# A change to a kernel

A Trainium2 kernel in raw Bass. Each change is traced through the code before it is run; then its result is given, and at the end why.

## The inputs

From the reference program:

~~~python
D_MODEL = 2048
BATCH = 1
SEQ = 256
DEPTH = 1
N_META = 16
D_ATTN = D_MODEL // 2
N_HEADS_SB = 16
HEAD_DIM_SB = D_ATTN // N_HEADS_SB
D_POOL = D_MODEL // 4
POOL_WINDOWS = (2, 4, 8, 16)
N_POOL_GROUPS = len(POOL_WINDOWS)
POOL_GROUP_DIM = D_POOL // N_POOL_GROUPS
D_CONV = D_MODEL // 4
CONV_WIDTH = 31
D_MIX = D_ATTN + D_POOL + D_CONV
D_IN_PROJ = 3 * D_ATTN + D_POOL + 2 * D_CONV
D_FF = ((8 * D_MODEL + 3 * 256 - 1) // (3 * 256)) * 256
BLOCK_Q = 128
EPS = 1e-6
kernel_name = "hybrid_stickbreak_pool_conformer_trunk"
_drawn_inputs = setup_inputs
def setup_inputs(seed: int = 0) -> dict:
    key = jax.random.key(seed)
    ks = jax.random.split(key, 20)
    f32 = jnp.float32
    def nrm(k, shape, scale):
        return jax.random.normal(k, shape, f32) * scale
    def gain(k, shape):
        return 1.0 + 0.05 * jax.random.normal(k, shape, f32)
    return {
        "x": nrm(ks[0], (BATCH, SEQ, D_MODEL), 1.0),
        "meta_tokens": nrm(ks[1], (N_META, D_MODEL), 1.0),
        "pre_mix_g": gain(ks[2], (DEPTH, D_MODEL)),
        "w_in": nrm(ks[3], (DEPTH, D_MODEL, D_IN_PROJ), D_MODEL ** -0.5),
        "w_pool": nrm(ks[4], (DEPTH, N_POOL_GROUPS, POOL_GROUP_DIM, POOL_GROUP_DIM), POOL_GROUP_DIM ** -0.5),
        "pool_scale": gain(ks[5], (DEPTH, D_POOL)),
        "w_dw": nrm(ks[6], (DEPTH, CONV_WIDTH, D_CONV), CONV_WIDTH ** -0.5),
        "b_dw": nrm(ks[7], (DEPTH, D_CONV), 0.02),
        "conv_ln_g": gain(ks[8], (DEPTH, D_CONV)),
        "conv_ln_b": nrm(ks[9], (DEPTH, D_CONV), 0.02),
        "w_pw": nrm(ks[10], (DEPTH, D_CONV, D_CONV), D_CONV ** -0.5),
        "mix_out_g": gain(ks[11], (DEPTH, D_MIX)),
        "w_out": nrm(ks[12], (DEPTH, D_MIX, D_MODEL), D_MIX ** -0.5),
        "post_mix_g": gain(ks[13], (DEPTH, D_MODEL)),
        "pre_ffn_g": gain(ks[14], (DEPTH, D_MODEL)),
        "w_gate": nrm(ks[15], (DEPTH, D_MODEL, D_FF), D_MODEL ** -0.5),
        "w_up": nrm(ks[16], (DEPTH, D_MODEL, D_FF), D_MODEL ** -0.5),
        "w_down": nrm(ks[17], (DEPTH, D_FF, D_MODEL), D_FF ** -0.5),
        "post_ffn_g": gain(ks[18], (DEPTH, D_MODEL)),
    }
def setup_inputs(seed=0):
    import zlib
    import numpy as np
    out = dict(_drawn_inputs(seed))
    spreads = {}
    factors = {'pool_scale': 2.684, 'b_dw': 3.513, 'conv_ln_b': 7.02}
    for name, (base, spread) in spreads.items():
        noise = np.random.default_rng([zlib.crc32(name.encode()), seed]).standard_normal(out[name].shape)
        drawn = base * np.exp(spread * noise) if base else spread * noise
        out[name] = __import__('jax').numpy.asarray(drawn.astype(out[name].dtype))
    for name, factor in factors.items():
        out[name] = (out[name] * factor).astype(out[name].dtype)
    return out
~~~

## The kernel

This version passes the check below. Parts that the changes do not touch are left out, as marked.

~~~python
from contextlib import ExitStack
import concourse.bass as bass
from concourse import mybir
F32 = mybir.dt.float32
F32R = mybir.dt.float32r
ALU = mybir.AluOpType
ACT = mybir.ActivationFunctionType
AX = mybir.AxisListType
P = 128
EPS = 1e-6
NEG = -1e30
WSLOTS = 4
CK = 4
BLK = 256
DCOLS = 512
LAG = 3
WARM_LOAD, WARM_SUM, WARM_ROWS, WARM_FFN = 5, 2, 10, 23
def build_trunk(nc, x, meta, pre_mix_g, w_in, w_pool, pool_scale, w_dw, b_dw, conv_ln_g, conv_ln_b, w_pw,
                mix_out_g, w_out, post_mix_g, pre_ffn_g, w_gate, w_up, w_down, post_ffn_g, out):
    _, SEQ, D = x.shape
    META = meta.shape[0]
    TOK = META + SEQ
    NQ = SEQ // P
    KT = D // P
    TAPS, DC = w_dw.shape[1], w_dw.shape[2]
    NPG, PG = w_pool.shape[1], w_pool.shape[2]
    DP = NPG * PG
    DA = D - DP - DC
    DH = 64
    FF = w_gate.shape[2]
    FT = FF // P
    CT = DC // P
    PT = DP // P
    KPAD = 3 * P
    GROUPS = DA // BLK
    HPG = BLK // DH
    assert NQ == 2 and P < TOK - P and TOK <= KPAD and PG == P
    Q_CONV = 0
    Q_POOL = Q_CONV + 4 * CK
    Q_ATT = Q_POOL + 2 * CK
    PER_G = 3 * CK
    Q_OUT = Q_ATT + GROUPS * PER_G
    FIRST = 5
    NOB = D // BLK
    Q_FFN = Q_OUT + NOB * CK
    NFB = FF // BLK
    Q_DOWN = Q_FFN + 2 * CK * NFB
    DN = D // DCOLS
    DCH = FT
    SC = (Q_ATT + PER_G)
    C_POOL, C_A, C_GATE = 3 * DA, 3 * DA + DP, 3 * DA + DP + DC
    def pair_at(n):
        g, h = n // HPG, n % HPG
        if g == GROUPS - 1:
            return Q_OUT + 1 + 4 * (h // 2)
        return SC + PER_G * g + 1 + 4 * (h // 2)
    NH = GROUPS * HPG
    PAIRS = NH // 2
    PAIR_AT = {pair_at(n): n // 2 for n in range(0, NH, 2)}
    SUMS, VALUES, NEAR = 3, 4, 2
    VT_AT = {SC + PER_G * g - 1: g for g in range(GROUPS)}
    Q_TAPS = Q_POOL + CK
    TAP_FROM = 3 * CK
    POOL_AT = Q_POOL + 2 * CK + LAG + 1
    TAP_ORDER = [(w, t) for pair in range(CT // 2) for w in range(TAPS) for t in (2 * pair, 2 * pair + 1)]
    TAPS_AT, n_taps = {}, 0
    for q in range(TAP_FROM, SC + PER_G + 4):
        many = 0 if q in (POOL_AT, POOL_AT + 1, pair_at(2) + SUMS + NEAR - 1) else 1 if q - NEAR in PAIR_AT else 2 if q + 1 - SUMS - NEAR in PAIR_AT else 4
        TAPS_AT[q] = range(n_taps, min(n_taps + many, len(TAP_ORDER)))
        n_taps = TAPS_AT[q].stop
    assert n_taps == len(TAP_ORDER)
    VEC_AT = CK
    HALF, QUART = D // 2, D // 4
    MSEG = P // META
    XBANKS = 6
    PE_MIX = Q_POOL + 12
    PE_SSP = Q_POOL + 16
    PE_LNM = Q_TAPS + TAPS - 1
    PE_LNV = PE_LNM + 4
    PE_PW = PE_LNV + 9
    PE_SSC = PE_PW + 6
    PE_SSA = Q_OUT + 13
    X_AGAIN = Q_OUT + 14
    OUT_K = KT // 2
    SIDE_G = DN_OUT = D // DCOLS
    OUT_G = 2 * DN_OUT
    OC = OUT_K // 2
    KT0 = {True: DA // P, False: 0}
    pool_bank = [0, 5]
    OUT_PIECES = [[slice(0, D // 2), slice(D // 2, D)],
                  [slice(0, D // 2), slice(D // 2, 3 * D // 4), slice(3 * D // 4, 7 * D // 8), slice(7 * D // 8, D)]]
    LAST = 4
    WIDE = 2 * DCOLS
    DW = D // WIDE
    NFG = FF // DCOLS
    NG = NFG + DW
    SEVEN_F, SEVEN_U = (0, 1, 2, 3), (11, 12, 13, 14, 15, 16, 17, 18, 19)
    SUM_AT = {4: 11, 10: 12, 12: 13, 18: 14, 22: 15, 24: 16, 28: 17, 32: 18, 36: 19}
    SUM_NO = {d: i for i, d in enumerate(SUM_AT.values())}
    F_SUM_AT = {10: 0, 12: 1, 13: 2, 14: 3}
    WITH_SPARE, WITH_SLOTS = range(1, 10), range(1, 9)
    ROUND = ["PPPPPPPP"] + ["PZPZPZZP" if g in WITH_SPARE else "PPZPZPZP" for g in range(1, NFG)] + ["PPPPZPPZPPZPPZPZPZPZPP", "PPPZPZPZPZPZPZPZPZPZPP"]
    BEGIN = [Q_FFN + KT * g for g in range(NFG)] + [Q_DOWN + FT * n for n in range(DW)]
    END = Q_DOWN + DW * FT
    def in_turn(g):
        sevens = list(SEVEN_F if g < NFG else SEVEN_U)[:ROUND[g].count("Z")]
        plain = sorted((d for d in range(len(ROUND[g])) if d not in sevens), key=lambda d: g < NFG or d not in SEVEN_U)
        return [(sevens if c == "Z" else plain).pop(0) for c in ROUND[g]]
    TURNS = [in_turn(g) for g in range(NG)]
    SEVENS = [(g, d) for g in range(NG) for d, c in zip(TURNS[g], ROUND[g]) if c == "Z"]
    SEVEN_NO = {gd: z for z, gd in enumerate(SEVENS)}
    SEVENS_TO = [sum(1 for k, _ in SEVENS if k <= g) for g in range(NG)]
    FOLD = [2 * ROUND[g].rindex("Z") + 1 if "Z" in ROUND[g] else -1 for g in range(NG)]
    QUARTERS = [(0, 0), (0, 1), (1, 0), (1, 1)]
    INNER_AT = 5
    FOLDS_F = len(QUARTERS) * (NFG - 1)
    assert DW == 2 and ROUND[NG - 1].endswith("P" * (LAST // 2)) and all(d in SUM_NO for d in SEVEN_U)
    def place_of(q):
        g = max(g for g in range(NG) if BEGIN[g] <= q)
        ch = q - BEGIN[g]
        return g, ch, TURNS[g][ch // 2]
    IN_PRODUCT = {BEGIN[g] + 3: g for g in WITH_SPARE}
    IN_FOLD = {BEGIN[g + 1] + 1: g for g in WITH_SPARE}
    BY_POOL = sorted([*IN_PRODUCT, *IN_FOLD])
    POOL_NO = {q: i for i, q in enumerate(BY_POOL)}
    def lo_by_dve(q):
        return q + 1 - sum(1 for a in BY_POOL if a <= q)
    def buffers_of(z):
        g, d = SEVENS[z]
        return (z - SEVENS_TO[g - 1] + 1) % 2 if g in WITH_SPARE else 0
    def before_in_buffers(z):
        return max((y for y in range(z) if buffers_of(y) == buffers_of(z)), default=None)
    RSLOTS = WSLOTS + 2
    RAW_AT, RAW_BEFORE, RAW_COUNT = {}, {}, {}
    last_in = {r: Q_FFN - WSLOTS + r for r in range(WSLOTS)}
    counts = {r: 16 * (Q_FFN // WSLOTS) if r < WSLOTS else 0 for r in range(RSLOTS)}
    for q in range(Q_FFN, END):
        if q % 2 == 0:
            last_in.update({r: last_in.get(r, -1) for r in range(WSLOTS, RSLOTS)})
            roomy = place_of(q)[0] in WITH_SLOTS
            at = min(range(0, RSLOTS if roomy else WSLOTS, 2), key=lambda r: last_in[r])
        r = at + q % 2
        counts[r] += 32 if place_of(q)[0] < NFG else 16
        RAW_AT[q], RAW_BEFORE[q], RAW_COUNT[q] = r, last_in[r], counts[r]
        last_in[r] = q
    assert Q_FFN % WSLOTS == 0
    def raw_at(q):
        return q % WSLOTS if q < Q_FFN else RAW_AT[q]
    def landed(q):
        return 16 * (q // WSLOTS + 1) if q < Q_FFN else RAW_COUNT[q]
    with ExitStack() as ctx:
        top = [(nc.sbuf_base + 63) // 64 * 64]
        def place(nbytes):
            at = top[0]
            top[0] += nbytes
            return at
        def sb_at(name, shape, dt, at):
            return nc.alloc_sbuf_tensor_at(name, shape, dt, offset=at)
        CE = CK * BLK
        CST = 640
        raw = sb_at("raw", [P, WSLOTS, CE], F32, place(4 * WSLOTS * CE))
        w_hi = sb_at("w_hi", [P, WSLOTS, CE], F32R, place(4 * WSLOTS * CE))
        w_lo = sb_at("w_lo", [P, WSLOTS, CE], F32R, place(4 * WSLOTS * CE))
        a_in = place(4 * KT * 2 * TOK)
        u = sb_at("u", [P, KT, 2, TOK], F32R, a_in)
        uf = sb_at("uf", [P, KT, 2, SEQ], F32R, a_in)
        gmix = sb_at("gmix", [P, D], F32, a_in + 4 * (KT * 2 * TOK - D))
        gbc = sb_at("gbc", [P, D], F32, a_in)
        a_acc, a_sums = a_in + 4 * D, a_in + 4 * D + 4 * NQ * WIDE
        f_acc = [sb_at("f_acc0", [P, NQ, WIDE], F32, a_acc), sb_at("f_acc1", [P, NQ, WIDE], F32, a_sums)]
        IN_U = (a_in + 8 * KT * TOK - a_sums) // (24 * P)
        sums_u = sb_at("sums_u", [P, IN_U, 3, 2, P], F32R, a_sums)
        rows_d = f_acc[0][:, 0, 0:2 * SEQ].rearrange("p (k t) -> p k t", k=2)
        sums_d = f_acc[0][:, 0, 2 * SEQ:2 * SEQ + 4 * P].rearrange("p (s t) -> p s t", s=4)
        a_xt = place(4 * KT * SEQ)
        ysb = sb_at("ysb", [P, NQ, D], F32, a_xt)
        tx = sb_at("tx", [P, 4, DCOLS], F32, a_xt)
        t_lo = sb_at("t_lo", [P, 4, DCOLS], F32R, a_xt)
        t_hi = sb_at("t_hi", [P, 4, DCOLS], F32R, a_xt + 16 * DCOLS)
        a_inner = top[0] + 4 * KT * SEQ + 4 * CST
        a_spare = a_inner + 4 * 4 * max(WITH_SPARE) * 2 * SEQ
        tx2 = sb_at("tx2", [P, 4, DCOLS], F32, a_spare)
        t_lo2 = sb_at("t_lo2", [P, 4, DCOLS], F32R, a_spare)
        t_hi2 = sb_at("t_hi2", [P, 4, DCOLS], F32R, a_spare + 16 * DCOLS)
        sums_of, hi_of, lo_of = (tx, tx2), (t_hi, t_hi2), (t_lo, t_lo2)
        raw_x = sb_at("raw_x", [P, 2, CE], F32, a_inner + 4 * 4 * max(WITH_SLOTS) * 2 * SEQ)
        def raw_of(q):
            r = raw_at(q)
            return raw[:, r, :] if r < WSLOTS else raw_x[:, r - WSLOTS, :]
        def raw_pair(q):
            r = raw_at(q)
            return raw[:, r:r + 2, :] if r < WSLOTS else raw_x[:, :, :]
        rows_u = tx[:, 0, :].rearrange("p (k t) -> p k t", k=2)
        sums_w = tx[:, 1, :].rearrange("p (s t) -> p s t", s=4)
        xs = sb_at("xs", [P, NQ, D], F32, a_xt)
        diag = xs[:, 0, 0:NQ * P].rearrange("p (m t) -> p m t", m=NQ)
        a_y = place(4 * KT * SEQ)
        h2rows = sb_at("h2rows", [P, NQ, D], F32, a_y)
        sums_f = sb_at("sums_f", [P, len(SEVEN_F), 4, 2, P], F32R, a_y)
        gated = [sb_at("gated0", [P, DCOLS], F32, a_in + 4 * KT * 2 * SEQ), sb_at("gated1", [P, DCOLS], F32, a_inner + 4 * FT * 2 * SEQ)]
        assert 4 * DCOLS <= 8 * KT * (TOK - SEQ)
        sums_y = sb_at("sums_y", [P, max(len(SEVEN_U) - IN_U, 1), 3, 2, P], F32R, a_y)
        assert 32 * P * len(SEVEN_F) <= 4 * KT * SEQ and 24 * P * (len(SEVEN_U) - IN_U) <= 4 * KT * SEQ
        side = sb_at("side", [P, KT * SEQ], F32, a_y)
        a_c = place(4 * CST)
        cst = sb_at("cst", [P, CST], F32, a_c)
        cst_r = sb_at("cst_r", [P, CST], F32R, a_c)
        a_ff = place(4 * FT * 2 * SEQ)
        place(4 * DCOLS)
        assert a_inner == a_ff and a_spare + 32 * DCOLS <= a_ff + 4 * FT * 2 * SEQ
        ffn = sb_at("ffn", [P, FT, 2, SEQ], F32R, a_ff)
        AR = (FT - KT) * 2 * SEQ
        arena = sb_at("arena", [P, AR], F32, a_ff + 4 * KT * 2 * SEQ)
        arena_r = sb_at("arena_r", [P, AR], F32R, a_ff + 4 * KT * 2 * SEQ)
        assert top[0] <= nc.sbuf_usable_end
        def carve(tensor, at, *dims):
            n = 1
            for d in dims:
                n *= d
            ap = tensor[:, at:at + n]
            if len(dims) == 2:
                ap = ap.rearrange("p (a b) -> p a b", a=dims[0])
            if len(dims) == 3:
                ap = ap.rearrange("p (a b c) -> p a b c", a=dims[0], b=dims[1])
            return ap, at + n
        ident, c = carve(cst, 0, P)
        ones, c = carve(cst, c, P)
        NV = 3 * KT + PT + 3 * CT
        NB = NV - KT
        vec, c = carve(cst, c, NV)
        dw, c = carve(cst, c, TAPS * CT)
        eps, c = carve(cst, c, 1)
        ss0, c = carve(cst, c, 3)
        ssx, c = carve(cst, c, NQ, 2)
        ident_r, _ = carve(cst_r, c, P)
        blk, c = carve(cst, c, P)
        r0, c = carve(cst, c, 3)
        ssd, c = carve(cst, c, NQ, DN)
        sst, c = carve(cst, c, NQ)
        rd, c = carve(cst, c, NQ)
        ra, c = carve(cst, c, NQ)
        ssy, c = carve(cst, c, NQ, DN)
        ssr, c = carve(cst, c, NQ)
        r1, c = carve(cst, c, NQ)
        ssh, c = carve(cst, c, NQ)
        r2c, c = carve(cst, c, NQ)
        assert c <= CST
        V_PRE, V_MIX, V_FFN = 0, KT, 2 * KT
        V_PS, V_BDW = 3 * KT, 3 * KT + PT
        V_LNG, V_LNB = V_BDW + CT, V_BDW + 2 * CT
        wpw, c = carve(side, 0, CT, DC)
        wpl, c = carve(side, c, NPG, PG)
        sq4, c = carve(side, c, CT, SEQ)
        xmt = sq4[:, 0, :].rearrange("p (k t) -> p k t", k=KT)
        xmg = sq4[:, 1, :].rearrange("p (k t) -> p k t", k=KT)
        acc_o, c = carve(side, c, SEQ)
        sq_o, c = carve(side, c, SEQ)
        assert c <= KT * SEQ
        GP = TAPS - 1
        SM = TOK - META + (TOK - P) + (TOK - 2 * P)
        S0, S1, S2 = 0, TOK - META, TOK - META + TOK - P
        glu, c = carve(arena, 0, CT, GP + TOK)
        xsm = arena[:, c:c + D // MSEG]
        cy, c = carve(arena, c, CT, SEQ)
        mf, c = carve(arena, c, CT, SEQ)
        mask, c = carve(arena, c, SM)
        negtri_r, _ = carve(arena_r, c, P)
        negtri, c = carve(arena, c, P)
        negones_r, _ = carve(arena_r, c, P)
# ... lines 270 to 305 left out
        ps = ctx.enter_context(nc.psum_tensor("ps", [P, 8, 512], F32))
        def sem(name):
            return ctx.enter_context(nc.semaphore(name))
# ... lines 309 to 347 left out
        t_made, t_hi_done, t_lo_done, t_used, s_step, s_hi, s_lo, x0_kept, x_step, fold_done, x_hi, x_lo, \
            ident_rounded, f_turned, h2_kept, h2_back0, h2_back1 = (sem(n) for n in ("t_made", "t_hi_done", "t_lo_done", "t_used", "s_step", "s_hi", "s_lo",
                                              "x0_kept", "x_step", "fold_done", "x_hi", "x_lo", "ident_rounded", "f_turned",
                                              "h2_kept", "h2_back0", "h2_back1"))
        h2_back = [h2_back0, h2_back1]
        def tiles(w):
            return w.rearrange("a (kt p) n -> p (a kt) n", p=P)
        win_v, wout_v, wg_v, wu_v, wd_v = tiles(w_in), tiles(w_out), tiles(w_gate), tiles(w_up), tiles(w_down)
        out_v = out.rearrange("a (m p) d -> p (a m) d", p=P)
        def acc_of(m, cols):
            n = cols.start // WIDE
            return f_acc[n][:, m, cols.start - n * WIDE:cols.stop - n * WIDE]
        def quarter(g, m, j):
            return ps[:, 4 * (g % 2) + 2 * j + m, :]
        def sevens_bank(g, k):
            return ps[:, 4 * ((g + 1) % 2) + k, :]
        def row_sum_of(g, d, s, h):
            if g < NFG:
                return sums_f[:, SEVEN_F.index(d), s, h, :]
            i = SUM_NO[d]
            return sums_u[:, i, s, h, :] if i < IN_U else sums_y[:, i - IN_U, s, h, :]
        def three_sums_of(d, h):
            i = SUM_NO[d]
            return sums_u[:, i, :, h, :] if i < IN_U else sums_y[:, i - IN_U, :, h, :]
        def turned_at(kt, m):
            if kt < CK:
                return ps[:, 4 + 2 * m + kt // 2, kt % 2 * P:(kt % 2 + 1) * P]
            return ps[:, 4 + kt % CK, m * P:(m + 1) * P]
        SCALED = ((1, 0, 12, 16), (2, 1, 6, 10), (3, 1, 10, 16))
# ... lines 377 to 500 left out
            def add_tiles(src, n):
                pool.tensor_tensor(sq4[:, 0:2, :], src[:, 0:2, :], src[:, 2:4, :], ALU.add).then_inc(tiles_added, 1)
                pool.wait_ge(tiles_added, 2 * n - 1)
                pool.tensor_tensor(sq4[:, 0, :], sq4[:, 0, :], sq4[:, 1, :], ALU.add).then_inc(tiles_added, 1)
# ... lines 505 to 522 left out
        def hi_view(ap):
            return ap.bitcast(F32)
        def x_turned(kt, lo=0, hi=SEQ):
            at = kt // XBANKS % 2 * SEQ
            return ps[:, 2 + kt % XBANKS, at + lo:at + hi]
        @block.scalar
        def _(act):
            def split_hi(q, slot, turn):
                act.wait_ge(raw_landed[raw_at(q)], landed(q))
                if not isinstance(q, int) or q >= WSLOTS:
                    act.wait_ge(chunks_used, q - WSLOTS + 1)
                act.activation(w_hi[:, slot, :], raw_of(q), ACT.Copy).then_inc(hi_done, 1)
            def split(q):
                split_hi(q, q % WSLOTS, q // WSLOTS)
            step = [0]
            def inv_rms(dst, src, n, done):
                act.activation(dst, src, ACT.Ln, bias=eps[0:dst.shape[0]], scale=1.0 / n).then_inc(log_step, 1)
                step[0] += 1
                act.wait_ge(log_step, step[0])
                act.activation(dst, dst, ACT.Exp, scale=-0.5).then_inc(done, 1)
# ... lines 543 to 561 left out
            def input_tiles(kts):
                for kt in kts:
                    act.wait_ge(u_made, kt + 1)
                    act.activation(u[:, kt, 0, META:TOK], x_turned(kt), ACT.Copy,
                                   scale=vec[:, V_PRE + kt:V_PRE + kt + 1]).then_inc(u_hi, 1)
# ... lines 567 to 589 left out
            def weights(pr):
                act.wait_ge(lw_done, pr + 1)
                act.activation(wt[:, pr % 2], wt[:, pr % 2], ACT.Exp).then_inc(wt_done, 1)
# ... lines 593 to 599 left out
            def y_squares(n, m):
                act.wait_ge(y_done, NQ * n + m + 1)
                if n or m:
                    act.wait_ge(y_sq, NQ * n + m)
                act.activation(h2rows[:, NQ - 1, D - DCOLS:D], ysb[:, m, n * DCOLS:(n + 1) * DCOLS], ACT.Square,
                               accum_out=ssy[:, m, n:n + 1]).then_inc(y_sq, 1)
# ... lines 606 to 713 left out
            def mixed_rms(m):
                act.wait_ge(ssr_done, m + 1)
                inv_rms(r1[:, m:m + 1], ssr[:, m:m + 1], D, r1_done)
            def first_input_hi(m, *kts):
                for kt in kts:
                    act.wait_ge(turned, CK * m + kt // 2 * 2 + 2)
                    act.activation(uf[:, kt, 0, m * P:(m + 1) * P], turned_at(kt, m), ACT.Copy,
                                   scale=vec[:, V_FFN + kt:V_FFN + kt + 1]).then_inc(h2_hi, 1)
            def input_hi(quad):
                for kt in range(quad * CK, (quad + 1) * CK):
                    act.wait_ge(turned, 2 * quad * CK + CK + kt % CK + 1)
                    act.activation(uf[:, kt, 0, :], ps[:, 4 + kt % CK, 0:SEQ], ACT.Copy,
                                   scale=vec[:, V_FFN + kt:V_FFN + kt + 1]).then_inc(h2_hi, 1)
            def row_squares(m):
                act.wait_ge(rows_done, 7 + m)
                act.activation(yg[:, m, :], h2rows[:, m, :], ACT.Square, accum_out=ssh[:, m:m + 1]).then_inc(h2_sq, 1)
# ... lines 730 to 753 left out
            def silu(b):
                for m in range(NQ):
                    if b:
                        act.wait_ge(fold_done, len(QUARTERS) * (b - 1) + m + 1)
                    else:
                        act.wait_ge(chunks_used, BEGIN[1])
                        act.wait_ge(r2c_done, 1)
                        act.wait_ge(h2_kept, 16 * NQ)
                    act.wait_ge(f_turned, b)
                    act.activation(gated[m][:, :], quarter(b, m, 0), ACT.Silu, scale=r2c[:, m:m + 1]).then_inc(silu_done, 1)
            def inner_hi(b):
                act.wait_ge(f_turned, b + 1)
                act.copy(ffn[:, 4 * b:4 * b + 4, 0, :],
                         ps[:, 4 * (b % 2) + 2:4 * (b % 2) + 4, :].rearrange("p b (c t) -> p (b c) t", c=2)).then_inc(f_hi, 1)
            def input_sums_hi(i):
                act.wait_ge(s_step, 5 * (i + 1))
                act.wait_ge(h2_kept, 16 * NQ)
                act.wait_ge(h2_sq, NQ)
                act.copy(sums_f[:, i, :, 0, :], sums_w).then_inc(s_hi, 2)
            def first_half_hi(q):
                slot = q % WSLOTS
                act.wait_ge(raw_landed[raw_at(q)], landed(q))
                act.wait_ge(chunks_used, q - WSLOTS + 1)
                act.copy(w_hi[:, slot, 0:DCOLS], raw_of(q)[:, 0:DCOLS]).then_inc(hi_done, 1)
            def weight_sums_hi(z):
                b = buffers_of(z)
                for h in range(2):
                    act.wait_ge(t_made, 3 * z + h + 2)
                    act.copy(hi_of[b][:, 2 * h:2 * h + 2, :], sums_of[b][:, 2 * h:2 * h + 2, :]).then_inc(t_hi_done, 1)
            def row_sums_hi(d):
                i = SUM_NO[d] + len(SEVEN_F)
                act.wait_ge(s_step, 5 * (i + 1))
                if (NFG, d) not in SEVEN_NO:
                    act.wait_ge(chunks_used, Q_DOWN + 2 * TURNS[NFG].index(d) + 1)
                act.copy(three_sums_of(d, 0), sums_d[:, 0:3, :]).then_inc(s_hi, 1)
                act.copy(ffn[:, 2 * d, 0, P:SEQ], sums_d[:, 3, :]).then_inc(s_hi, 1)
            def squares(g, m, j, k):
                if k:
                    act.wait_ge(dsq_done, k)
                c = 2 * (g - NFG) + j
                act.activation(tx[:, 0, :], quarter(g, m, j), ACT.Square,
                               accum_out=ssd[:, m, c:c + 1]).then_inc(dsq_done, 1)
            def first_block_kept(g):
                act.wait_ge(t_used, 4 * SEVENS_TO[g])
                x0 = tx[:, 0, :] if g < NFG else f_acc[g - NFG][:, 0, 0:DCOLS]
                act.copy(x0, sevens_bank(g, 0)).then_inc(x0_kept, 1)
            for q in range(Q_FFN + 10, END + 4):
                if q in IN_FOLD:
                    first_block_kept(IN_FOLD[q])
                if q < END:
                    g, ch, d = place_of(q)
                    z = SEVEN_NO.get((g, d))
                    if z is not None and ch % 2 == 0:
                        first_half_hi(q)
                    elif q in IN_PRODUCT:
                        if g > 1:
                            split(q)
                        silu(g - 1)
                        if g == 1:
                            split(q)
                        weight_sums_hi(z)
                    else:
                        split(q)
                        if z is not None:
                            weight_sums_hi(z)
                    if g == 0 and ch == 10:
                        row_squares(1)
                    if g == 0 and ch == 11:
                        act.wait_ge(h2_sq, NQ)
                        inv_rms(r2c, ssh, D, r2c_done)
                        act.preload_act_table_set("silu_and_others")
                    if 1 <= g <= NFG and ch == 3 and q not in IN_PRODUCT:
                        silu(g - 1)
                    if 1 <= g <= NFG and ch == INNER_AT:
                        inner_hi(g - 1)
                    if g == 0 and ch - 1 in F_SUM_AT:
                        input_sums_hi(F_SUM_AT[ch - 1])
                    if g == NFG and ch - 1 in SUM_AT:
                        row_sums_hi(SUM_AT[ch - 1])
                    if g == NFG and ch == 4:
                        act.preload_act_table_set("natural_log_exp_and_others")
                        act.wait_ge(chunks_used, Q_DOWN)
                        act.dma_start(gbc[:, :], post_ffn_g.to_broadcast([P, D])).then_inc(gbc_landed, 16)
                g, ch, d = place_of(q - 4)
                if ch == FOLD[g] and q not in IN_FOLD:
                    first_block_kept(g)
                if g == NFG and ch == FT - 1:
                    for k, (m, j) in enumerate(QUARTERS):
                        act.wait_ge(fold_done, FOLDS_F + k + 1)
                        squares(g, m, j, k)
            for k, (m, j) in enumerate(QUARTERS):
                if k < len(QUARTERS) - 1:
                    act.wait_ge(fold_done, FOLDS_F + len(QUARTERS) + k + 1)
                else:
                    act.wait_ge(half_made, len(QUARTERS))
                squares(NG - 1, m, j, len(QUARTERS) + k)
                if j == 1:
                    act.wait_ge(sst_done, m + 1)
                    inv_rms(rd[:, m:m + 1], sst[:, m:m + 1], D, rd_done)
        @block.vector
        def _(dve):
            def split_lo(q, slot):
                dve.wait_ge(hi_done, q + 1)
                dve.tensor_tensor(w_lo[:, slot, :], raw_of(q), hi_view(w_hi[:, slot, :]),
                                  ALU.subtract).then_inc(lo_done, 1)
            def split(q):
                split_lo(q, q % WSLOTS)
            for m in range(NQ):
                dve.wait_ge(x_landed[m], 16)
                dve.scalar_tensor_tensor(xs[:, m, 0:HALF], xr[:, m, 0:HALF], 1.0, xr[:, m, 0:HALF], ALU.mult, ALU.mult,
                                         accum_out=ssx[:, m, 0:1]).then_inc(ss_dve, 1)
                dve.wait_ge(ss_dve, 2 * m + 1)
                dve.wait_ge(ss_act, m + 2)
                dve.tensor_tensor(ss0[:, m:m + 1], ssx[:, m, 0:1], ssx[:, m, 1:2], ALU.add).then_inc(ss_dve, 1)
                dve.wait_ge(r0_done, m + 2)
                dve.wait_ge(const_ready, 1)
                dve.tensor_scalar(diag[:, m, :], ident, r0[:, m:m + 1], None, ALU.mult).then_inc(diag_made, 1)
            def input_tiles(kts):
                for kt in kts:
                    dve.wait_ge(u_hi, kt + 1)
                    dve.scalar_tensor_tensor(u[:, kt, 1, META:TOK], x_turned(kt), vec[:, V_PRE + kt:V_PRE + kt + 1],
                                             hi_view(u[:, kt, 0, META:TOK]), ALU.mult, ALU.subtract).then_inc(u_lo, 1)
            dve.wait_ge(half_hi, 1)
            dve.tensor_tensor(w_lo[:, 0, 0:DCOLS], raw[:, 0, 0:DCOLS], hi_view(w_hi[:, 0, 0:DCOLS]),
                              ALU.subtract).then_inc(half_lo, 1)
            input_tiles(range(0, 2))
            dve.wait_ge(hi_done, 1)
            dve.tensor_tensor(w_lo[:, 0, DCOLS:CE], raw[:, 0, DCOLS:CE], hi_view(w_hi[:, 0, DCOLS:CE]),
                              ALU.subtract).then_inc(lo_done, 1)
            input_tiles(range(2, 6))
            split(1)
            input_tiles(range(6, 10))
            split(2)
            input_tiles(range(10, 14))
            split(3)
            input_tiles(range(14, 16))
            mask2 = mask.rearrange("p (a t) -> p a t", a=1).to_broadcast([P, 2, SM])
            def masked(pr):
                dve.wait_ge(z_made, pr + 1)
                dve.tensor_tensor(zm, ps[:, 5:7, 0:SM], mask2, ALU.add).then_inc(zm_done, 1)
            def softplus(pr):
                dve.wait_ge(lg_done, pr + 1)
                dve.scalar_tensor_tensor(sp, zm, 0.0, lg, ALU.max, ALU.add).then_inc(sp_done, 1)
            def softplus_split(pr):
                dve.wait_ge(sp_done, pr + 1)
                dve.tensor_copy(sp_hi, sp).then_inc(sp_hi_done, 1)
                dve.wait_ge(sp_hi_done, pr + 1)
                dve.tensor_tensor(sp_lo, sp, hi_view(sp_hi), ALU.subtract).then_inc(sp_lo_done, 1)
            def log_weights(pr):
                dve.wait_ge(sum_made, pr + 1)
                if pr >= 2:
                    dve.wait_ge(o_made, pr - 1)
                dve.scalar_tensor_tensor(wt[:, pr % 2], ps[:, 5:7, 0:SM], 0.0, mask2,
                                         ALU.min, ALU.add).then_inc(lw_done, 1)
# ... lines 908 to 918 left out
            def both(r):
                return r.rearrange("p (a t) -> p a t", a=1).to_broadcast([P, 2, SEQ])
            def attn_part(n, m):
                cols = slice(n * DCOLS, (n + 1) * DCOLS)
                dve.wait_ge(part_kept, n + 1)
                dve.wait_ge(ra_done, 1)
                dve.scalar_tensor_tensor(ysb[:, m, cols], ps[:, 2 * ((n + 1) % 2) + m, :], ra[:, m:m + 1], ysb[:, m, cols],
                                         ALU.mult, ALU.add).then_inc(y_done, 1)
            def gained(n, m):
                cols = slice(n * DCOLS, (n + 1) * DCOLS)
                dve.wait_ge(y_done, NQ * n + m + 1)
                dve.tensor_tensor(yg[:, m, cols], ysb[:, m, cols], gmix[:, cols], ALU.mult).then_inc(yg_done, 1)
            def row_sum(m):
                dve.wait_ge(y_sq, NQ * (DN_OUT - 1) + m + 1)
                dve.tensor_reduce(ssr[:, m:m + 1], ssy[:, m, :], AX.X, ALU.add).then_inc(ssr_done, 1)
            def rows(m, n):
                cols = slice(n * DCOLS, (n + 1) * DCOLS)
                dve.wait_ge(r1_done, m + 1)
                dve.wait_ge(yg_done, NQ * n + m + 1)
                dve.scalar_tensor_tensor(h2rows[:, m, cols], yg[:, m, cols], r1[:, m:m + 1], xrow[:, m, cols],
                                         ALU.mult, ALU.add).then_inc(rows_done, 1)
            def first_input_lo(m, *kts):
                for kt in kts:
                    dve.wait_ge(h2_hi, CK * m + kt // 2 * 2 + 2)
                    cols = slice(m * P, (m + 1) * P)
                    dve.scalar_tensor_tensor(uf[:, kt, 1, cols], turned_at(kt, m), vec[:, V_FFN + kt:V_FFN + kt + 1],
                                             hi_view(uf[:, kt, 0, cols]), ALU.mult, ALU.subtract).then_inc(h2_lo, 1)
            def input_lo(*kts):
                for kt in kts:
                    dve.wait_ge(h2_hi, CK + kt + 1)
                    dve.scalar_tensor_tensor(uf[:, kt, 1, :], ps[:, 4 + kt % CK, 0:SEQ],
                                             vec[:, V_FFN + kt:V_FFN + kt + 1], hi_view(uf[:, kt, 0, :]),
                                             ALU.mult, ALU.subtract).then_inc(h2_lo, 1)
# ... lines 952 to 1075 left out
            def inner_product(b):
# ... lines 1077 to 1080 left out
                for m in range(NQ):
                    dve.wait_ge(silu_done, NQ * b + m + 1)
                    dve.wait_ge(r2c_done, 1)
                    if b:
                        dve.wait_ge(fold_done, len(QUARTERS) * (b - 1) + NQ + m + 1)
                        dve.wait_ge(f_turned, b)
                    dve.scalar_tensor_tensor(gated[m][:, :], quarter(b, m, 1), r2c[:, m:m + 1], gated[m][:, :],
                                             ALU.mult, ALU.mult).then_inc(p_done, 1)
            def inner_lo(b):
                dve.wait_ge(f_hi, b + 1)
                dve.tensor_tensor(ffn[:, 4 * b:4 * b + 4, 1, :],
                                  ps[:, 4 * (b % 2) + 2:4 * (b % 2) + 4, :].rearrange("p b (c t) -> p (b c) t", c=2),
                                  hi_view(ffn[:, 4 * b:4 * b + 4, 0, :]), ALU.subtract).then_inc(f_lo, 1)
            def first_half_lo(q):
                slot = q % WSLOTS
                dve.wait_ge(hi_done, q + 1)
                dve.tensor_tensor(w_lo[:, slot, 0:DCOLS], raw_of(q)[:, 0:DCOLS], hi_view(w_hi[:, slot, 0:DCOLS]),
                                  ALU.subtract).then_inc(lo_done, 1)
            def weight_sums(q, z):
                two_chunks = raw_pair(q - 1)
                b11, b12, b22 = (two_chunks[:, k, j * DCOLS:(j + 1) * DCOLS] for k, j in ((0, 0), (0, 1), (1, 1)))
                for k in range(2):
                    dve.wait_ge(raw_landed[raw_at(q - 1 + k)], landed(q - 1 + k))
                sums, y = sums_of[buffers_of(z)], before_in_buffers(z)
                if z <= 1:
                    dve.wait_ge(s_lo, 2 * len(SEVEN_F))
                if y is not None:
                    dve.wait_ge(t_used, 4 * y + 1)
                if y is not None and buffers_of(z) == 0:
                    dve.wait_ge(fold_done, len(QUARTERS) * max(min(SEVENS[z][0], NFG) - 1, 0))
                dve.tensor_tensor(sums[:, 0, :], b12, b11, ALU.add).then_inc(t_made, 1)
                first_half_lo(q - 1)
                if y is not None:
                    dve.wait_ge(t_used, 4 * y + (4 if buffers_of(y) else 2))
                dve.wait_ge(t_made, 3 * z + 1)
                dve.tensor_tensor(sums[:, 1, :], b22, sums[:, 0, :], ALU.subtract).then_inc(t_made, 1)
                if y is not None:
                    dve.wait_ge(t_used, 4 * y + 4)
                dve.wait_ge(t_made, 3 * z + 2)
                dve.tensor_tensor(sums[:, 2:4, :], two_chunks[:, :, 0:DCOLS],
                                  sums[:, 1:2, :].to_broadcast([P, 2, DCOLS]), ALU.add).then_inc(t_made, 1)
            def weight_sums_lo(z):
                b = buffers_of(z)
                dve.wait_ge(t_made, 3 * z + 3)
                for h in range(2):
                    dve.wait_ge(t_hi_done, 2 * z + h + 1)
                    dve.tensor_tensor(lo_of[b][:, 2 * h:2 * h + 2, :], sums_of[b][:, 2 * h:2 * h + 2, :],
                                      hi_view(hi_of[b][:, 2 * h:2 * h + 2, :]), ALU.subtract).then_inc(t_lo_done, 1)
            def four_sums(i, hi, lo, r, s):
                a11, a12, a21, a22 = (r[:, k, m * P:(m + 1) * P] for m in range(2) for k in range(2))
                dve.tensor_tensor(r, hi_view(hi), hi_view(lo), ALU.add).then_inc(s_step, 1)
                dve.wait_ge(s_step, 5 * i + 1)
                dve.tensor_tensor(s[:, 0, :], a21, a22, ALU.add).then_inc(s_step, 1)
                dve.tensor_tensor(s[:, 3, :], a11, a21, ALU.subtract).then_inc(s_step, 1)
                dve.wait_ge(s_step, 5 * i + 2)
                dve.tensor_tensor(s[:, 1, :], s[:, 0, :], a11, ALU.subtract).then_inc(s_step, 1)
                dve.wait_ge(s_step, 5 * i + 4)
                dve.tensor_tensor(s[:, 2, :], a12, s[:, 1, :], ALU.subtract).then_inc(s_step, 1)
            def input_sums(i):
                d = SEVEN_F[i]
                dve.wait_ge(h2_lo, KT + CK)
                dve.wait_ge(y_sq, NQ * DN)
                dve.wait_ge(yg_done, NQ * DN)
                four_sums(i, uf[:, 2 * d:2 * d + 2, 0, :], uf[:, 2 * d:2 * d + 2, 1, :], rows_u, sums_w)
            def input_sums_lo(i):
                dve.wait_ge(s_step, 5 * (i + 1))
                dve.wait_ge(s_hi, 2 * (i + 1))
                dve.tensor_tensor(sums_f[:, i, :, 1, :], sums_w, hi_view(sums_f[:, i, :, 0, :]),
                                  ALU.subtract).then_inc(s_lo, 2)
            def row_sums(d):
                dve.wait_ge(chunks_used, Q_DOWN)
                dve.wait_ge(f_lo, d // 2 + 1)
                four_sums(SUM_NO[d] + len(SEVEN_F), ffn[:, 2 * d:2 * d + 2, 0, :], ffn[:, 2 * d:2 * d + 2, 1, :], rows_d, sums_d)
            def row_sums_lo(d):
                i = SUM_NO[d] + len(SEVEN_F)
                dve.wait_ge(s_step, 5 * (i + 1))
                dve.wait_ge(s_hi, 2 * (i + 1))
                dve.tensor_tensor(three_sums_of(d, 1), sums_d[:, 0:3, :], hi_view(three_sums_of(d, 0)),
                                  ALU.subtract).then_inc(s_lo, 1)
                dve.tensor_tensor(ffn[:, 2 * d, 1, P:SEQ], sums_d[:, 3, :], hi_view(ffn[:, 2 * d, 0, P:SEQ]),
                                  ALU.subtract).then_inc(s_lo, 1)
            def folded(g, m, j):
                if g < NFG:
                    return tx[:, 2 * m + j, :]
                return f_acc[g - NFG][:, m, j * DCOLS:(j + 1) * DCOLS]
            def fold_sums(g):
                m1, m5, m7, m6 = (sevens_bank(g, k) for k in range(4))
                x0, x1, x2, x3 = (folded(g, m, j) for m, j in QUARTERS)
                dve.wait_ge(t_used, 4 * SEVENS_TO[g])
                dve.wait_ge(x0_kept, g)
                dve.tensor_tensor(x3, m6, x0, ALU.subtract).then_inc(x_step, 1)
                dve.wait_ge(x_step, 4 * g - 3)
                x12 = tx[:, 1:3, :] if g < NFG else f_acc[g - NFG].rearrange("p m (j w) -> p (m j) w", j=2)[:, 1:3, :]
                m57 = ps[:, 4 * ((g + 1) % 2) + 1:4 * ((g + 1) % 2) + 3, :]
                dve.tensor_tensor(x12, m57, x3.rearrange("p (a w) -> p a w", a=1).to_broadcast([P, 2, DCOLS]),
                                  ALU.add).then_inc(x_step, 2)
                dve.wait_ge(x_step, 4 * g - 1)
                dve.tensor_tensor(x3, m5, x2, ALU.add).then_inc(x_step, 1)
            def fold(g, m, j):
                dve.wait_ge(x_step, 4 * g)
                if g < NFG:
                    dve.wait_ge(chunks_used, BEGIN[g + 1])
                dve.tensor_tensor(quarter(g, m, j), quarter(g, m, j), folded(g, m, j),
                                  ALU.subtract if (m, j) == (1, 0) else ALU.add).then_inc(fold_done, 1)
            def fold_up(g):
                dve.tensor_tensor(ps[:, 4 * (g % 2) + 2:4 * (g % 2) + 4, :], ps[:, 4 * (g % 2) + 2:4 * (g % 2) + 4, :],
                                  tx.rearrange("p (m j) w -> p j m w", j=2)[:, 1], ALU.add).then_inc(fold_done, 2)
            def scaled_quarter(g, m, j, k):
                n = g - NFG
                dve.wait_ge(dsq_done, k + 1)
                if n < DW - 1 or (m, j) != QUARTERS[-1]:
                    dve.wait_ge(fold_done, FOLDS_F + k + 1)
                cols = slice(j * DCOLS, (j + 1) * DCOLS)
                dve.tensor_tensor(f_acc[n][:, m, cols], quarter(g, m, j),
                                  gbc[:, n * WIDE + j * DCOLS:n * WIDE + (j + 1) * DCOLS], ALU.mult).then_inc(f_done, 1)
            for q in range(Q_FFN + 10, END + 4):
                if q < END:
                    g, ch, d = place_of(q)
                    z = SEVEN_NO.get((g, d))
                    if q in IN_PRODUCT:
                        weight_sums(q, z)
                    if 1 <= g <= NFG and ch == 3:
                        dve.wait_ge(chunks_used, BEGIN[g])
                        inner_product(g - 1)
                    if z is None and q not in POOL_NO:
                        split(q)
                    elif q in IN_PRODUCT:
                        weight_sums_lo(z)
                    elif z is not None and ch % 2:
                        weight_sums(q, z)
                        split(q)
                        weight_sums_lo(z)
                    if 1 <= g <= NFG and ch == INNER_AT:
                        inner_lo(g - 1)
                    if g == 0 and ch - 1 in F_SUM_AT:
                        input_sums_lo(F_SUM_AT[ch - 1])
                    if g == 0 and ch in F_SUM_AT:
                        input_sums(F_SUM_AT[ch])
                    if g == NFG and ch - 1 in SUM_AT:
                        row_sums_lo(SUM_AT[ch - 1])
                    if g == NFG and ch in SUM_AT:
                        row_sums(SUM_AT[ch])
                g, ch, d = place_of(q - 4)
                if ch == FOLD[g]:
                    fold_sums(g)
                if g == NFG and ch == FT - 1:
                    dve.wait_ge(chunks_used, q - 3)
                    dve.wait_ge(gbc_landed, 16)
                    for m, j in QUARTERS:
                        fold(g, m, j)
                    for k, (m, j) in enumerate(QUARTERS):
                        scaled_quarter(g, m, j, k)
            last_x = f_acc[DW - 1][:, NQ - 1, DCOLS:WIDE]
            dve.wait_ge(x_step, 4 * (NG - 1))
            dve.tensor_copy(t_hi[:, 0, :], last_x).then_inc(x_hi, 1)
            dve.wait_ge(x_hi, 1)
            dve.tensor_tensor(t_lo[:, 3, :], last_x, hi_view(t_hi[:, 0, :]), ALU.subtract).then_inc(x_lo, 1)
            def last_fold(k):
                dve.wait_ge(half_made, k + 1)
                fold(NG - 1, *QUARTERS[k])
            def last_scaled(k):
                scaled_quarter(NG - 1, *QUARTERS[k], len(QUARTERS) + k)
            def token_sum(m):
                dve.wait_ge(dsq_done, len(QUARTERS) + 2 * m + 2)
                dve.tensor_reduce(sst[:, m:m + 1], ssd[:, m, :], AX.X, ALU.add).then_inc(sst_done, 1)
            def residual(m):
                dve.wait_ge(rd_done, m + 1)
                dve.wait_ge(f_done, len(QUARTERS) + 2 * m + 2)
                dve.wait_ge(h2_back[m], 16)
                for piece in OUT_PIECES[m]:
                    dve.scalar_tensor_tensor(acc_of(m, piece), acc_of(m, piece), rd[:, m:m + 1],
                                             h2rows[:, m, piece], ALU.mult, ALU.add).then_inc(res_done, 1)
            last_fold(0)
            last_fold(1)
            last_scaled(0)
            token_sum(0)
            last_scaled(1)
            last_fold(2)
            residual(0)
            last_scaled(2)
            token_sum(1)
            last_scaled(3)
            residual(1)
        @block.tensor
        def _(pe):
            def products(q, slot, kts, rhs, outs, first, last, one_bank):
                pe.wait_ge(lo_done, q + 1)
                for k, kt in enumerate(kts):
                    x_hi, x_lo = rhs(kt)
                    for m in range(2):
                        at = slice(k * BLK + m * P, k * BLK + (m + 1) * P)
                        start = first and k == 0
                        pe.matmul(outs[m], w_hi[:, slot, at], x_hi, start=start and not (one_bank and m), stop=False,
                                  skip_group_check=True)
                        pe.matmul(outs[m], w_hi[:, slot, at], x_lo, start=False, stop=False, skip_group_check=True)
                        mm = pe.matmul(outs[m], w_lo[:, slot, at], x_hi, start=False,
                                       stop=last and k == len(kts) - 1, skip_group_check=True)
                mm.then_inc(chunks_used, 1)
            def pairs(q, slot, kts, fresh, bank, first, last):
                pe.wait_ge(lo_done, q + 1)
                for k, kt in enumerate(kts):
# ... lines 1282 to 1290 left out
            def normed(kt, lo=0):
                return u[:, kt, 0, lo:TOK], u[:, kt, 1, lo:TOK]
            def merged(kt):
                return ffn[:, kt, 0, :], ffn[:, kt, 1, :]
            def two(bank):
                return [ps[:, bank, 0:SEQ], ps[:, bank, SEQ:2 * SEQ]]
            def wide(bank):
                return [ps[:, bank, 0:TOK], ps[:, bank + 1, 0:TOK]]
            def column_sums(dst, srcs, made):
                for n, s in enumerate(srcs):
                    mm = pe.matmul(dst, ones, s, start=n == 0, stop=n == len(srcs) - 1)
                mm.then_inc(made, 1)
            def keep_warm(n):
                for _ in range(n):
                    pe.matmul(ps[:, 1, 0:P], ones, ones, start=True, stop=True)
# ... lines 1306 to 1338 left out
            LATER = {0: [(1, range(6, 10))], 1: [(1, range(10, 12)), (0, range(12, 14)), (1, range(12, 14))],
# ... lines 1340 to 1366 left out
            def proj(q0, outs, one_bank=False, lo=0):
                for s in range(CK):
                    early_work(q0 + s)
                    pe.wait_ge(u_lo, (s + 1) * CK)
                    products(q0 + s, s, range(s * CK, (s + 1) * CK), lambda kt: normed(kt, lo), outs,
                             s == 0, s == CK - 1, one_bank)
# ... lines 1373 to 1420 left out
            def values(kt):
                g, t = 2 * kt // HPG, 2 * kt % HPG // 2
                pe.wait_ge(wt_done, kt + 1)
                if kt:
                    pe.wait_ge(o_lo, kt)
                for k, (at, t0) in enumerate(tiles_of):
                    for e in range(2):
                        mm = pe.matmul(ps[e * DH:(e + 1) * DH, 7, t * SEQ + t0 - META:(t + 1) * SEQ],
                                       vT[g % 2][:, k, t * P + e * DH:t * P + (e + 1) * DH],
                                       wt[:, kt % 2, e, at:at + TOK - t0], start=k == 0, stop=k == 2,
                                       skip_group_check=True)
                mm.then_inc(o_made, 1)
# ... lines 1433 to 1549 left out
            def turn(quad, halves):
                if quad:
                    pe.wait_ge(h2_lo, CK + quad * CK)
                for m in halves:
                    for kt in range(quad * CK, (quad + 1) * CK):
                        pe.transpose(turned_at(kt, m), h2rows[:, m, kt * P:(kt + 1) * P], ident).then_inc(turned, 1)
# ... lines 1556 to 1566 left out
            def three(o, a, b, start=False, stop=False):
                pe.matmul(o, a[0], b[0], start=start, stop=False)
                pe.matmul(o, a[0], b[1], start=False, stop=False)
                return pe.matmul(o, a[1], b[0], start=False, stop=stop)
            def left(g, kt, m):
                src = uf if g < NFG else ffn
                return [src[:, kt, h, m * P:(m + 1) * P] for h in range(2)]
            def right(q, j):
                at = slice(j * DCOLS, (j + 1) * DCOLS)
                return [w_hi[:, q % WSLOTS, at], w_lo[:, q % WSLOTS, at]]
            def weights_split(q):
                if q in POOL_NO:
                    pe.wait_ge(lo_pool, POOL_NO[q] + 1)
                else:
                    pe.wait_ge(lo_done, lo_by_dve(q))
            def plain_products(q, quarters):
                g, ch, d = place_of(q)
                kt, chs = 2 * d + ch % 2, 2 * len(ROUND[g])
                weights_split(q)
                if g >= NFG:
# ... lines 1587 to 1597 left out
                def row_sum(s):
                    return [row_sum_of(g, d, s, h) for h in range(2)]
                def weight_sum(t):
                    return [hi_of[buffers_of(z)][:, t, :], lo_of[buffers_of(z)][:, t, :]]
# ... lines 1602 to 1633 left out
            def turn_inner(b):
                pe.wait_ge(p_done, NQ * (b + 1))
                for m in range(NQ):
                    for t in range(4):
                        at = t % 2 * SEQ + m * P
                        mm = pe.transpose(ps[:, 4 * (b % 2) + 2 + t // 2, at:at + P], gated[m][:, t * P:(t + 1) * P], ident)
                mm.then_inc(f_turned, 1)
            def idle(n):
                for _ in range(n):
                    pe.matmul(ps[:, 3, 0:SEQ], ffn[:, 0, 0, 0:P], ffn[:, 0, 0, :], start=True, stop=True)
# ... lines 1644 to 1659 left out
            for g in range(1, NG):
                if g == 1:
                    pe.wait_ge(h2_lo, CK + KT)
                else:
                    pe.wait_ge(x_step, 4 * (g - 1))
                chs = 2 * len(ROUND[g])
                for ch in range(chs if g < NG - 1 else chs - LAST):
                    q = BEGIN[g] + ch
                    if g <= NFG and ch == 2 and g not in WITH_SPARE:
                        turn_inner(g - 1)
                    if (g, TURNS[g][ch // 2]) not in SEVEN_NO:
                        plain_products(q, QUARTERS).then_inc(chunks_used, 1)
                        if g in WITH_SPARE and ch == 4:
                            seven_products(q - 2, 1)
                    elif ch % 2 == 0:
                        seven_products(q, 0 if g in WITH_SPARE and ch == 2 else None)
            late = [(0, 0, FT - LAST, FT - 1), (0, 1, FT - LAST, FT - 1), (0, 0, FT - 1, FT), (0, 1, FT - 1, FT),
                    (1, 0, FT - LAST, FT), (1, 1, FT - LAST, FT)]
# ... lines 1678 to 1687 left out
_INS = ['x', 'meta_tokens', 'pre_mix_g', 'w_in', 'w_pool', 'pool_scale', 'w_dw', 'b_dw', 'conv_ln_g', 'conv_ln_b',
        'w_pw', 'mix_out_g', 'w_out', 'post_mix_g', 'pre_ffn_g', 'w_gate', 'w_up', 'w_down', 'post_ffn_g']
def kernel(**inputs):
# ... lines 1691 to 1695 left out
    for name in _INS:
        a = np.ascontiguousarray(inputs[name])
        arrays[f"in_{name}"] = a
        args.append(nc.dram_tensor(f"in_{name}", a.shape, mybir.dt.from_np(a.dtype), kind="ExternalInput").ap())
    out = nc.dram_tensor("out", inputs["x"].shape, F32, kind="ExternalOutput").ap()
# ... lines 1701 to 1704 left out
~~~

## The check

Each version is built for the chip and then run in the instruction-level simulator with its race detector on. The run must end, and the outputs must be finite and agree with the reference within bounds. A version can fail by a data race, a semaphore race, a deadlock, NaN or inf, wrong values, a read of memory that it has not written, or a refusal by the build. The simulator fills memory that was never written with NaN and refuses most reads of bytes that still belong to an earlier tile.

## Change 1, to the kernel above

~~~diff
--- before.py
+++ after.py
@@ -95,11 +95,12 @@
     NFG = FF // DCOLS
     NG = NFG + DW
     SEVEN_F, SEVEN_U = (0, 1, 2, 3), (11, 12, 13, 14, 15, 16, 17, 18, 19)
-    SUM_AT = {4: 11, 10: 12, 12: 13, 18: 14, 22: 15, 24: 16, 28: 17, 32: 18, 36: 19}
+    SUM_AT = {(NFG, 6): 11, (NFG, 10): 12, (NFG, 14): 13, (NFG, 16): 14, (NFG, 20): 15, (NFG, 24): 16, (NFG, 28): 17,
+              (NFG, 32): 18, (NFG + 1, 8): 19}
     SUM_NO = {d: i for i, d in enumerate(SUM_AT.values())}
     F_SUM_AT = {10: 0, 12: 1, 13: 2, 14: 3}
     WITH_SPARE, WITH_SLOTS = range(1, 10), range(1, 9)
-    ROUND = ["PPPPPPPP"] + ["PZPZPZZP" if g in WITH_SPARE else "PPZPZPZP" for g in range(1, NFG)] + ["PPPPZPPZPPZPPZPZPZPZPP", "PPPZPZPZPZPZPZPZPZPZPP"]
+    ROUND = ["PPPPPPPP"] + ["PZPZPZZP" if g in WITH_SPARE else "PPZPZPZP" for g in range(1, NFG)] + ["PPPPZPZPPZPZPZPZPZPZPP", "PPPZPZPZPZPZPZPZPZPZPP"]
     BEGIN = [Q_FFN + KT * g for g in range(NFG)] + [Q_DOWN + FT * n for n in range(DW)]
     END = Q_DOWN + DW * FT
     def in_turn(g):
@@ -170,8 +171,6 @@
         f_acc = [sb_at("f_acc0", [P, NQ, WIDE], F32, a_acc), sb_at("f_acc1", [P, NQ, WIDE], F32, a_sums)]
         IN_U = (a_in + 8 * KT * TOK - a_sums) // (24 * P)
         sums_u = sb_at("sums_u", [P, IN_U, 3, 2, P], F32R, a_sums)
-        rows_d = f_acc[0][:, 0, 0:2 * SEQ].rearrange("p (k t) -> p k t", k=2)
-        sums_d = f_acc[0][:, 0, 2 * SEQ:2 * SEQ + 4 * P].rearrange("p (s t) -> p s t", s=4)
         a_xt = place(4 * KT * SEQ)
         ysb = sb_at("ysb", [P, NQ, D], F32, a_xt)
         tx = sb_at("tx", [P, 4, DCOLS], F32, a_xt)
@@ -207,6 +206,8 @@
         cst_r = sb_at("cst_r", [P, CST], F32R, a_c)
         a_ff = place(4 * FT * 2 * SEQ)
         place(4 * DCOLS)
+        rows_d = gated[0][:, :].rearrange("p (k t) -> p k t", k=2)
+        sums_d = gated[1][:, :].rearrange("p (s t) -> p s t", s=4)
         assert a_inner == a_ff and a_spare + 32 * DCOLS <= a_ff + 4 * FT * 2 * SEQ
         ffn = sb_at("ffn", [P, FT, 2, SEQ], F32R, a_ff)
         AR = (FT - KT) * 2 * SEQ
@@ -828,8 +829,8 @@
                         inner_hi(g - 1)
                     if g == 0 and ch - 1 in F_SUM_AT:
                         input_sums_hi(F_SUM_AT[ch - 1])
-                    if g == NFG and ch - 1 in SUM_AT:
-                        row_sums_hi(SUM_AT[ch - 1])
+                    if (g, ch - 1) in SUM_AT:
+                        row_sums_hi(SUM_AT[g, ch - 1])
                     if g == NFG and ch == 4:
                         act.preload_act_table_set("natural_log_exp_and_others")
                         act.wait_ge(chunks_used, Q_DOWN)
@@ -1150,6 +1151,7 @@
             def row_sums(d):
                 dve.wait_ge(chunks_used, Q_DOWN)
                 dve.wait_ge(f_lo, d // 2 + 1)
+                dve.wait_ge(f_turned, NFG)
                 four_sums(SUM_NO[d] + len(SEVEN_F), ffn[:, 2 * d:2 * d + 2, 0, :], ffn[:, 2 * d:2 * d + 2, 1, :], rows_d, sums_d)
             def row_sums_lo(d):
                 i = SUM_NO[d] + len(SEVEN_F)
@@ -1216,10 +1218,10 @@
                         input_sums_lo(F_SUM_AT[ch - 1])
                     if g == 0 and ch in F_SUM_AT:
                         input_sums(F_SUM_AT[ch])
-                    if g == NFG and ch - 1 in SUM_AT:
-                        row_sums_lo(SUM_AT[ch - 1])
-                    if g == NFG and ch in SUM_AT:
-                        row_sums(SUM_AT[ch])
+                    if (g, ch - 1) in SUM_AT:
+                        row_sums_lo(SUM_AT[g, ch - 1])
+                    if (g, ch) in SUM_AT:
+                        row_sums(SUM_AT[g, ch])
                 g, ch, d = place_of(q - 4)
                 if ch == FOLD[g]:
                     fold_sums(g)
~~~

### Trace

1. The diff, in order.
- `SUM_AT` is re-keyed by (round, chunk). The sums for d = 11..18 stay in round NFG, those of d = 11, 13, 14 and 15 at new chunks, and d = 19 moves to round NFG+1, chunk 8.
- `ROUND[NFG]` becomes `"PPPPZPZPPZPZPZPZPZPZPP"`, which alters TURNS, SEVENS and the z numbers.
- `rows_d` and `sums_d` leave `f_acc[0]`. They become views of `gated[0]` and `gated[1]`.
- The ACT guard for `row_sums_hi` uses the tuple key.
- `row_sums` gains `dve.wait_ge(f_turned, NFG)`.
- The DVE guards for `row_sums_lo` and `row_sums` use the tuple key.

2. Constants. D = 2048 and KT = 16. D_FF = (17151 // 768) * 256 = 22 * 256 = 5632, so FT = 44, NFG = 11, DW = 2 and NG = 13. Rounds 11 and 12 have 44 chunks, or 22 positions, each.

3. The new round string. It has 22 characters, with Z at positions 4, 6, 9, 11, 13, 15, 17, 19, which is eight. The old one had seven. `SEVEN_U[:8]` gives 11..18. The leftover 19 sorts first among the plain ones, so TURNS[11] begins 19, 0, 1, 2, 11, 3, 12, 4, 5, 13. The sevens start at chunks 8, 12, 18, 22, 26, 30, 34, 38 for d = 11..18. FOLD[11] = 2*19+1 = 39, unchanged. The string still ends in "PP", and round 12 still takes all nine sevens.

4. Are row sums ready before their use? The sums come at chunks 6, 10, 14, 16, 20, 24, 28, 32, with hi and lo one chunk later: 7, 11, 15, 17, 21, 25, 29, 33. The uses are at 8, 12, 18, 22, 26, 30, 34, 38. Each lo precedes its use in program order. For d = 19 the sums are made at round 12, chunks 8 and 9, and used at position 19, chunk 38. The values still come in order 11..19, so `SUM_NO` and the thresholds `5 * (i + 1)` and `2 * (i + 1)` still follow issue order. This closes.

5. Does d = 19 overwrite `ffn[:, 38, :, P:SEQ]` before its plain product? That product is chunk 0 of round 11. `row_sums_hi` sees (NFG, 19) absent from SEVEN_NO and waits for `chunks_used` of Q_DOWN + 1. The DVE write of the low part follows `s_hi`, so it inherits that wait. Closed.

6. Can the new `f_turned` wait deadlock? `turn_inner(10)` is issued on PE at round 11, chunk 2, because 11 is not in WITH_SPARE. The first `row_sums(11)` on DVE stands at chunk 6, after `split(6)`. That split needs `hi_done`, for which ACT waited until `chunks_used` reached Q_DOWN + 3, so chunk 2 and the transposes before it are past. No cycle. The wait also orders the last PE reads of gated 0 and 1 before the new writes.

7. Shapes of the new views. Each gated tensor is [P, 512] F32. `rows_d` is 2 x 256 and `sums_d` is 4 x 128, so both fit. All operands are VectorE and ScalarE accesses in SBUF, which is legal. `gated[1]` lies at a_inner + 4*FT*2*SEQ, the 2048 bytes reserved by `place(4 * DCOLS)`, beyond ffn. No printed tensor shares them.

8. What shares the bytes of `gated[0]`? Its start is a_in + 4*16*2*256 = a_in + 32768, and its end is a_in + 34816. `a_sums` = a_in + 8192 + 8192 = a_in + 16384. IN_U = (34816 - 16384) // 3072 = 18432 // 3072 = 6, with no remainder. `sums_u` therefore covers a_in + 16384 to a_in + 34816. Entry 5 covers 31744 to 34816: s = 0 takes 31744..32768, and s = 1 and s = 2 take 32768..34816. `rows_d` is exactly `sums_u[:, 5, 1:3, :, :]`. The former `rows_d` at a_in + 8192 was clear of it.

9. Who owns entry 5? SUM_NO[16] = 5, and `row_sum_of` returns `sums_u[:, i, s, h, :]` when i < IN_U, so it holds the row sums of d = 16. ACT writes h = 0 in `row_sums_hi(16)` and DVE writes h = 1 in `row_sums_lo(16)`, both at chunk 25. Is the fill itself harmed by `rows_d`? ACT waits for `s_step` of 5*(i+1), so all five steps of d = 16 have finished reading `rows_d`. The fill is sound.

10. The next writer. At chunk 28 DVE runs `row_sums(17)`, whose first instruction is `dve.tensor_tensor(r, hi_view(hi), hi_view(lo), ALU.add)` with r = `rows_d`. It replaces the s = 1 and s = 2 sums of d = 16 with activations of d = 17. The product of d = 16 starts at chunk 30 and waits for weight splits that DVE issues after this write. It therefore reads the wrong operands on every schedule. Rows 15 and earlier use entries 0..4, which end at 31744, and are unharmed.

11. Is there also an unordered pair? DVE issues `row_sums(18)` at chunk 32 and writes `rows_d` again. Its waits are `chunks_used` of Q_DOWN, `f_lo` of 10 and `f_turned` of 11. Just before it stands `split(32)`, whose `hi_done` follows an ACT wait for `chunks_used` of q - 3 = Q_DOWN + 29. The seven products of chunks 30 and 31 lie beyond that count. The DVE work for chunk 31, `weight_sums`, waits on `t_used` only up to 4*y + 4, that is, the previous seven, d = 15. The `t_used` of d = 16 is first awaited at chunk 35. So no printed wait puts PE's reads of `sums_u[:, 5, 1:3]` before this write.

12. Do they meet in time? PE can begin chunk 31 only after `split(31)`. DVE goes on with `split(32)` and `row_sums(18)` at once. PE has many matmuls on that pair, so overlap is likely. The body of `seven_products` is left out, but the DVE side shows every wait before its write, and none covers these reads.

13. Round 12. `row_sums(19)` at chunk 8 writes `rows_d` once more. d = 16 is used there at position 13, chunk 26, and gets garbage again. `f_acc[1]` over `sums_u` is written only at the end, as before.

14. Remaining places. `fold_sums(11)` writes `f_acc[0]`, which no longer holds rows or sums, so moving d = 19 into round 12 is safe for that tensor. `buffers_of` gives 0 for rounds 10 and up, and z chains by `before_in_buffers`. IN_PRODUCT and IN_FOLD depend only on rounds up to 10, so the eighth seven does not disturb them.

15. Weighing. Overlaying `rows_d` on `sums_u` entry 5 is a certain fault. Values would be finite but wrong by the end. During the run, before any comparison, the DVE write at chunk 32 is unordered against PE's reads at chunks 30 and 31, which the race detector should report first. The forecast is a data race, with wrong values as the runner-up.

Verdict before the run: it fails with a data race (chance of passing: 3 in 100).

### Result

The version read memory that it had not written, or went out of bounds.

~~~text
RuntimeError: Attempt to read data for sbuf tensor sums_u_58 (id: 15) accessed memory that's potentially conflicting with
  - gated0_70 (line 159, 
~~~

## Trying a fix

Steps 8 to 10 found it: the `sums_u_58` read meets `gated0_70` bytes, since `rows_d` covers `sums_u[:, 5, 1:3]`. Line 159 is the `alloc_sbuf_tensor_at` call in `sb_at`, through which `gated0` is placed; the rest is cut. `IN_U` must stop at `gated[0]`, giving 16384 // 3072 = 5; `sums_y` holds d = 16.

~~~diff
--- before.py
+++ after.py
@@ -170,5 +170,5 @@
         a_acc, a_sums = a_in + 4 * D, a_in + 4 * D + 4 * NQ * WIDE
         f_acc = [sb_at("f_acc0", [P, NQ, WIDE], F32, a_acc), sb_at("f_acc1", [P, NQ, WIDE], F32, a_sums)]
-        IN_U = (a_in + 8 * KT * TOK - a_sums) // (24 * P)
+        IN_U = (a_in + 8 * KT * SEQ - a_sums) // (24 * P)
         sums_u = sb_at("sums_u", [P, IN_U, 3, 2, P], F32R, a_sums)
         a_xt = place(4 * KT * SEQ)
~~~

`sums_u` now ends at a_in + 31744, below `gated[0]` at a_in + 32768. `sums_y` grows to four entries, 12288 of 16384 bytes, so its assert holds; its writes follow `chunks_used` of Q_DOWN, after `sums_f` is dead. The risk is the left-out reload of `h2rows` over `sums_y`. The old last entry already touched both of its rows, so that reload likely waits long enough. Left-out waits for d = 19 in round 12 are the other risk. Chance of passing: 83 in 100.

The patched version passed the check.

The pass confirms that the overlap was the only fault the check meets here, and that the reload of `h2rows`, whose waits are left out, tolerates four entries in `sums_y`; it does not show by what margin, and the patched version was not run on a chip. The patch cures the fault and gives up no part of the change. `rows_d` could instead lie past the three entries of `sums_y`; that was not run, and it too would rest on the left-out waits of the reload.

## Why change 1 failed

The rule is in the stated check: most reads are refused when their bytes now belong to another tensor. The refused read is likely the tensor engine's, in the products of d = 16. In the passing kernel, `rows_d` lay in `f_acc[0]`, and `gated[0]` had its last turn before entry 5 was filled.

By the code, a chip would be harmed too: it would multiply with activations of d = 17, or of d = 18 if the write at chunk 32 comes first, in place of the s = 1 and s = 2 sums of d = 16 (not run).

The trace in hindsight. Steps 8 to 10 hold and decide the case. Step 15 went wrong in turning them into an outcome: "the DVE write at chunk 32 is unordered against PE's reads at chunks 30 and 31, which the race detector should report first". It treated the certain overwrite of step 10 as merely finite wrong values. The check refuses "most reads of bytes that still belong to an earlier tile", and the two tensors are separately named. The write at chunk 28 precedes the read at chunk 30 on every schedule, so that read is refused unless a race with the write at chunk 32 is reported first. Step 12's "overlap is likely" was only a possibility and was ranked above the certain overwrite.

The unordered pair of step 11 was not reported by the run. The patched version lacks it, because the sums of d = 16 no longer share bytes with `rows_d`.

To carry over. When scratch is moved onto a named tensor whose bytes another tensor also covers, list what is live there between the scratch write and the next read. If a read under the other name follows that write on every schedule, and nothing rewrites the bytes under that other name in between, forecast the refused read ahead of a possible race or wrong values.
